# A change to a kernel

A Trainium2 kernel in Tile. Each change is traced through the code before it is run; then its result is given, and at the end why.

## The inputs

From the reference program:

~~~python
D_MODEL = 1024
BATCH = 1
SEQ = 512
DEPTH = 1
MIX_WIDTH = D_MODEL
CONV_CH = MIX_WIDTH // 2
RWKV_CH = MIX_WIDTH - CONV_CH
RWKV_HEAD = 64
RWKV_HEADS = RWKV_CH // RWKV_HEAD
CONV_WIDTH = 31
LORA_W = 64
LORA_A = 64
LORA_G = 128
RWKV_PROJ = 3 * RWKV_CH + LORA_W + LORA_A + LORA_G
IN_PROJ = 2 * CONV_CH + RWKV_PROJ
RWKV_SPLITS = [RWKV_CH, 2 * RWKV_CH, 3 * RWKV_CH, 3 * RWKV_CH + LORA_W, 3 * RWKV_CH + LORA_W + LORA_A]
PEER_HEADS = 8
PEER_NKEYS = 128
PEER_EXPERTS = PEER_NKEYS * PEER_NKEYS
PEER_DQ = 256
PEER_TOPK = 16
PEER_CHUNK = 128
RMS_EPS = 1e-6
LN_EPS = 1e-5
GN_EPS = 64e-5
F32 = jnp.float32
DEPTH_2 = 2
N_A = DEPTH_2 // 2
N_B = DEPTH_2 - N_A
DIFF_HEADS = 8
DIFF_HEAD_DIM = 64
DIFF_V_DIM = 2 * DIFF_HEAD_DIM
DIFF_QK_WIDTH = DIFF_HEADS * 2 * DIFF_HEAD_DIM
DIFF_V_WIDTH = DIFF_HEADS * DIFF_V_DIM
MLA_HEADS = 8
MLA_NOPE = 128
MLA_ROPE = 64
MLA_V = 128
Q_LORA = 384
KV_LORA = 256
D_FF = 4 * D_MODEL
ROPE_THETA = 10000.0
EPS = 1e-6
SUBLN_EPS = 1e-5
def setup_inputs(seed=0):
    out = dict(first_inputs(seed))
    for name, value in second_inputs(seed + 1).items():
        if name != "x":
            out[name + "_2"] = value
    return out
def setup_inputs(seed=0):
    import zlib
    import numpy as np
    out = dict(_drawn_inputs(seed))
    spreads = {}
    factors = {'norm_mix_g': 4.313,
     'conv_ln_w': 4.015,
     'conv_ln_b': 3.507,
     'rwkv_a0': 3.829,
     'rwkv_k_k': 2.708,
     'rwkv_k_a': 2.687,
     'rwkv_gn_w': 7.374,
     'rwkv_gn_b': 3.138,
     'norm_ffn_g': 8.0,
     'attn_norm_g_2': 3.04,
     'lambda_q2_2': 8.0,
     'lambda_k2_2': 6.97,
     'subln_g_2': 4.493,
     'kv_in_norm_g_2': 8.0,
     'kv_norm_g_2': 8.0,
     'q_norm_g_2': 8.0,
     'mlp_norm_g_2': 2.766,
     'final_norm_g_2': 8.018,
     'lambda_q1_2': 6.306,
     'lambda_k1_2': 3.106}
    for name, (base, spread) in spreads.items():
        noise = np.random.default_rng([zlib.crc32(name.encode()), seed]).standard_normal(out[name].shape)
        drawn = base * np.exp(spread * noise) if base else spread * noise
        out[name] = __import__('jax').numpy.asarray(drawn.astype(out[name].dtype))
    for name, factor in factors.items():
        out[name] = (out[name] * factor).astype(out[name].dtype)
    return out
~~~

## The kernel

This version passes the check below. Parts that the changes do not touch are left out, as marked.

~~~python
import math
from contextlib import ExitStack
import numpy as np
import concourse.bass as bass
import concourse.tile as tile
from concourse import mybir
F32 = mybir.dt.float32
F32R = mybir.dt.float32r
BF16 = mybir.dt.bfloat16
I32 = mybir.dt.int32
U32 = mybir.dt.uint32
AF = mybir.ActivationFunctionType
OP = mybir.AluOpType
AX = mybir.AxisListType
PSUM = bass.MemoryType.PSUM
P = 128
S = 512
D = 1024
NT = S // P
CH = 32
EPS = 1e-6
LN_EPS = 1e-5
GN_EPS = 64e-5
# ... lines 24 to 28 left out
def _tables():
    f32 = np.float32
    i = np.arange(P)
    s, t = i[:, None], i[None, :]
    ident = np.eye(P)
    u, w = (i % 32)[:, None], np.arange(32)[None, :]
    near = (u // 16) == (w // 16)
    strict = 1.0 * (u < w)
    incl = 1.0 * (u <= w)
    ndt = -1.0 * (near & (u < w))
    nd = -1.0 * (near & (w < u))
# ... lines 40 to 49 stand in the diff
    cos, sin = np.cos(ang), np.sin(ang)
# ... lines 51 to 58 stand in the diff
ROFF = {}
_o = 0
for _n, _l in ROWS:
    ROFF[_n] = _o
# ... lines 63 to 69 stand in the diff
    COFF[_n] = _o
    _o += _l
NCOLS = _o
def _kcols(w, nc):
    k, n = w.shape
    return w.reshape(k // P, P, n // nc, nc).transpose(2, 1, 0, 3).reshape(n // nc, P, (k // P) * nc)
def _krows(w, kb, nc=512):
    k, n = w.shape
    return w.reshape(k // P // kb, kb, P, n // nc, nc).transpose(3, 0, 2, 1, 4).reshape(-1, P, kb * nc)
def pack(i):
    i = {k: np.asarray(v) for k, v in i.items()}
    a = {}
    cst, rope = _tables()
    a['cst'], a['rope'] = cst, rope
    a['x'] = i['x'].reshape(NT, P, D)
    a['rows'] = np.concatenate([i[n].reshape(-1) for n, _ in ROWS])
    cols = []
    for n, l in COLS:
        v = i[n].reshape(-1)
        if n == 'conv_dw_w':
# ... lines 90 to 92 left out
    a['cols'] = np.concatenate(cols, 1)
# ... lines 94 to 117 left out
    return {k: np.ascontiguousarray(v) for k, v in a.items()}
class K:
    def __init__(self, tc, A, out):
        self.tc, self.nc, self.A, self.out = tc, tc.nc, A, out
    def mark(self, label):
        pass
    def col(self, name, j, n=1):
        o = COFF[name] + j
        return self.cols[:, o:o + n]
    def row_bc(self, tile_ap, name, off, n):
        r = self.A['rows']
        self.nc.sync.dma_start(tile_ap, bass.AP(tensor=r.tensor, offset=r.offset + ROFF[name] + off, ap=[[0, P], [1, n]]))
    def rsqrt(self, a, n, sm):
        nc = self.nc
        y = sm.tile([P, n], F32, name="rsq_y", tag=f"rsq_y{n}")
        i = sm.tile([P, n], I32, name="rsq_i", tag=f"rsq_i{n}")
        t = sm.tile([P, n], F32, name="rsq_t", tag=f"rsq_t{n}")
        nc.vector.tensor_scalar(i, a.bitcast(I32), 1, None, op0=OP.logical_shift_right)
# ... lines 136 to 144 stand in the diff
        ss = sm.tile([P, 1], F32, name="rms_ss", tag="rms_ss")
        nc.scalar.activation(scratch, x, AF.Square, accum_out=ss)
        nc.vector.tensor_scalar(ss, ss, 1.0 / n, eps, op0=OP.mult, op1=OP.add)
        return self.rsqrt(ss, 1, sm)
    def split(self, src, hi, lo):
        self.nc.scalar.activation(hi, src, AF.Copy)
        if lo is not None:
            self.nc.vector.tensor_tensor(lo, src, hi.bitcast(F32), op=OP.subtract)
# ... lines 153 to 162 left out
    def mmx(self, out, l, r, start, stop):
        mm = self.nc.tensor.matmul
        if l[1] is None:
# ... lines 166 to 172 left out
        return tuple(None if z is None else z[ix] for z in parts)
    def to_T(self, src, dst, nk, off, ps_pool=None, tag="B"):
        nc = self.nc
        for k0 in range(0, nk, 4):
            n = min(4, nk - k0)
            ps = (ps_pool or self.psB).tile([P, 4, P], F32, name="tps", tag=tag)
            for k in range(n):
                nc.tensor.transpose(ps[:, k, :], src[:, (k0 + k) * P:(k0 + k + 1) * P], self.ident)
            hi, lo = self.at(dst, slice(None), slice(k0, k0 + n), slice(off, off + P))
            self.split(ps[:, :n, :], hi, lo)
    def act_tile(self, pool, nk, N, tag, parts=True):
# ... lines 184 to 187 left out
    def rows_proj(self, tiles, act, nk, w, ns, nc_, kb, sink, w0=0):
        nkp = nk // kb
        A_ = slice(None)
        for n in ns:
            accs = [self.psA.tile([P, 512], F32, name="acc", tag="A") for _ in tiles]
            for kp in range(nkp):
                wt = self.wload(self.A[w][n * nkp + kp + w0], kb * nc_, act[1] is not None)
                for j in range(len(tiles)):
                    for k in range(kb):
                        kk = kp * kb + k
                        self.mmx(accs[j][:, :nc_], self.at(act, A_, kk, slice(j * P, (j + 1) * P)),
                                 self.at(wt, A_, slice(k * nc_, (k + 1) * nc_)), kk == 0, kk == nk - 1)
            for j, t in enumerate(tiles):
                sink(j, t, n, accs[j][:, :nc_])
    def cols_proj(self, N, act, nk, w, pieces, nc_, sink):
        per = nc_ // P
        A_ = slice(None)
        for pc in pieces:
            wt = self.wload(self.A[w][pc], nk * nc_, act[1] is not None)
            for i in range(per):
                ps = self.psA.tile([P, 512], F32, name="acc", tag="A")
                for k in range(nk):
                    sl = slice(k * nc_ + i * P, k * nc_ + (i + 1) * P)
                    self.mmx(ps[:, :N], self.at(wt, A_, sl), self.at(act, A_, k), k == 0, k == nk - 1)
                sink(pc * per + i, ps[:, :N])
    def setup(self, ctx):
        tc, nc, A = self.tc, self.nc, self.A
        cp = self.cpool = ctx.enter_context(tc.tile_pool(name="consts", bufs=1))
        self.psA = ctx.enter_context(tc.tile_pool(name="psA", bufs=3, space=PSUM))
        self.psB = ctx.enter_context(tc.tile_pool(name="psB", bufs=3, space=PSUM))
        self.psV = ctx.enter_context(tc.tile_pool(name="psV", bufs=1, space=PSUM))
# ... lines 219 to 232 stand in the diff
        nc = self.nc
        sc = pool.tile([P, 8, 32], F32, name="silu_c")
        sg = pool.tile([P, 8], F32, name="sig_c")
        nc.vector.memset(sc, 0.0)
        c = self.col('c', 0, 8)
        nc.scalar.activation(sg, c, AF.Sigmoid)
        nc.vector.tensor_tensor(sc[:, :, 0], sg, c, op=OP.mult)
        self.silu_c = sc
    def ada_round(self, pool, r, sinks):
        nc = self.nc
        ps = self.psA.tile([P, 512], F32, name="ada_ps", tag="A")
        rows = pool.tile([P, 512], F32, name="ada_rows", bufs=1)
        nc.gpsimd.memset(rows, 0.0)
        for j in range(4):
            nc.sync.dma_start(rows[32 * j:32 * j + 1], self.A['ada_b'][4 * r + j:4 * r + j + 1])
        for j in range(4):
            n = 4 * r + j
            for kp in range(4):
                w, _ = self.wload(self.A['ada_w'][4 * n + kp], 1024, False)
                for k in range(2):
                    kk = 2 * kp + k
# ... lines 254 to 259 stand in the diff
            sinks[j](b)
    def affine_sinks(self, a, b, g):
        nc = self.nc
        def sh(h):
            return lambda ps: nc.scalar.activation(b[:, h * 512:(h + 1) * 512], ps, AF.Copy)
        def sc(h):
            sl = slice(h * 512, (h + 1) * 512)
            return lambda ps: nc.vector.scalar_tensor_tensor(a[:, sl], ps, 1.0, g[:, sl], op0=OP.add, op1=OP.mult)
        return [sh(0), sh(1), sc(0), sc(1)]
    def copy_sinks(self, b):
        return [(lambda ps, h=h: self.nc.scalar.activation(b[:, h * 512:(h + 1) * 512], ps, AF.Copy)) for h in range(2)]
    def s1_setup(self, ctx):
        tc, nc, A = self.tc, self.nc, self.A
        pool = lambda n, b=1: ctx.enter_context(tc.tile_pool(name=n, bufs=b))
        self.wpool, self.nraw = pool("w1"), 4
        self.small = pool("small1", 2)
        bp = self.bpool = pool("bc")
# ... lines 277 to 279 left out
        self.gt_mix = bp.tile([P, D], F32, name="gt_mix")
# ... lines 281 to 286 left out
        self.X = bp.tile([P, 4, 64], F32, name="X")
        nc.gpsimd.memset(self.X, 0.0)
        self.carry = bp.tile([P, 14], F32, name="carry")
        nc.gpsimd.memset(self.carry, 0.0)
        self.tail = bp.tile([P, 4, TAPS - 1], F32, name="tail")
        nc.gpsimd.memset(self.tail, 0.0)
        self.omka = bp.tile([P, 4], F32, name="omka")
        nc.vector.tensor_scalar(self.omka, self.col('rwkv_k_a', 0, 4), -1.0, 1.0, op0=OP.mult, op1=OP.add)
        self.ommu = bp.tile([P, 14], F32, name="ommu")
        nc.vector.tensor_scalar(self.ommu, self.col('rwkv_mu', 0, 14), -1.0, 1.0, op0=OP.mult, op1=OP.add)
# ... lines 297 to 303 stand in the diff
    def s1_loads(self):
        nc, A = self.nc, self.A
        self.row_bc(self.a_ffn, 'norm_ffn_g', 0, D)
        self.row_bc(self.gnw, 'rwkv_gn_w', 0, 512)
        self.row_bc(self.gnb, 'rwkv_gn_b', 0, 512)
        nc.sync.dma_start(self.lora, A['lora'])
        nc.sync.dma_start(self.g2, A['g2'])
    def norm_mod(self, x, a, b, u, scr):
# ... lines 312 to 330 stand in the diff
        xs = gp.tile([P, 14, N], F32, name="xs")
        cv = gp.tile([P, 4, TAPS - 1 + N], F32, name="cv")
        nc.vector.tensor_copy(cv[:, :, :TAPS - 1], self.tail)
        gates = {}
        def sink(oc, ps):
            if oc >= 8:
                j = oc - 8
                pc = pool.tile([P, 1 + N], F32, name="pc", bufs=2)
                nc.vector.tensor_copy(pc[:, 0:1], self.carry[:, j:j + 1])
                nc.scalar.activation(pc[:, 1:], ps, AF.Copy)
                d = pool.tile([P, N], F32, name="dsh", bufs=2)
                nc.scalar.activation(d, ps, AF.Copy, scale=self.ommu[:, j:j + 1])
                nc.vector.tensor_copy(self.carry[:, j:j + 1], pc[:, N:])
                nc.vector.scalar_tensor_tensor(xs[:, j, :], pc[:, :N], self.col('rwkv_mu', j), d, op0=OP.mult, op1=OP.add)
                if j == 12:
                    nc.scalar.activation(xs[0:64, 12, :], xs[0:64, 12, :], AF.Tanh)
                elif j == 13:
                    nc.scalar.activation(xs[:, 13, :], xs[:, 13, :], AF.Sigmoid)
            elif oc >= 4:
                gates[oc - 4] = pool.tile([P, N], F32, name="sgb", bufs=2)
                nc.scalar.activation(gates[oc - 4], ps, AF.Sigmoid)
            else:
                nc.vector.tensor_tensor(cv[:, oc, TAPS - 1:], ps, gates[oc], op=OP.mult)
        order = [20, 21] + list(range(8, 20)) + [4, 0, 5, 1, 6, 2, 7, 3]
        self.cols_proj(N, act, 8, 'w_in', order, P, sink)
        nc.vector.tensor_copy(self.tail, cv[:, :, N:])
        return xs, cv
    def s1_out(self, mix, tiles, act):
        nc, pool = self.nc, self.op
        xt = [pool.tile([P, D], F32, name="x1t", tag="x", bufs=2) for _ in tiles]
        for j, t in enumerate(tiles):
            nc.sync.dma_start(xt[j], self.A['x'][t])
        def sink(j, t, n, ps):
            sl = slice(n * 512, (n + 1) * 512)
            tmp = pool.tile([P, 512], F32, name="mo_t", bufs=1)
            nc.vector.tensor_tensor(tmp, ps, self.gt_mix[:, sl], op=OP.mult)
            nc.vector.tensor_tensor(xt[j][:, sl], xt[j][:, sl], tmp, op=OP.add)
        self.rows_proj(tiles, mix, 8, 'w_out', range(2), 512, 2, sink)
        for j, t in enumerate(tiles):
            nc.sync.dma_start(self.x1d[t], xt[j])
            u = pool.tile([P, D], F32, name="u2t", tag="u", bufs=1)
            self.norm_mod(xt[j], self.a_ffn, self.b_ffn, u, u)
            nc.sync.dma_start(self.u2d[t], u)
            self.to_T(u, act, 8, j * P, self.psA, "A")
    def rwkv(self, xs, mix, off):
        nc, pool, psB = self.nc, self.rp, self.psB
        r, k, v = xs[:, 0:4, :], xs[:, 4:8, :], xs[:, 8:12, :]
        TT, TS, STT, ACT, MM = nc.vector.tensor_tensor, nc.vector.tensor_scalar, nc.vector.scalar_tensor_tensor, nc.scalar.activation, nc.tensor.matmul
        HS = [slice(64 * h, 64 * h + 64) for h in range(2)]
        CS = [slice(32 * c, 32 * c + 32) for c in range(4)]
        PR = range(4)
        def arr(tag, *shape):
            return pool.tile([P] + list(shape or (4, P)), F32, name=tag, tag=tag)
        def bank(name, *shape):
# ... lines 385 to 391 stand in the diff
                MM(ps[:, p, :], self.lora[HS[half], p * P:(p + 1) * P], xs[HS[half], 12, :], start=True, stop=True)
            for p in PR:
# ... lines 394 to 407 stand in the diff
        w = arr("w", 4, 4, CH + 1)
        nc.gpsimd.memset(w[:, :, :, 0:1], 1.0)
        clc = cl.rearrange("p a (c s) -> p a c s", s=CH)
        for p in PR:
            ACT(w[:, p, :, 1:], clc[:, p], AF.Exp, scale=-DEC)
        winv = arr("W0")
        ACT(winv, cl, AF.Exp, scale=DEC)
        AR = arr("AR", 4, 2, P)
        for p in PR:
            TT(AR[:, p, 0].rearrange("q (c s) -> q c s", s=CH), kk[:, p].rearrange("q (c s) -> q c s", s=CH), w[:, p, :, :CH], op=OP.mult)
        t4 = arr("W3")
        for p in PR:
            ACT(t4[:, p, :], a[:, p, :], AF.Identity, scale=self.col('rwkv_k_a', p), bias=self.omka[:, p:p + 1])
        TT(kk, kk, a, op=OP.mult)
        beta = kk
        TT(beta, kk, winv, op=OP.mult)
        TT(k, k, t4, op=OP.mult)
        kap = winv
        TT(kap, k, winv, op=OP.mult)
        for p in PR:
            TT(AR[:, p, 1].rearrange("q (c s) -> q c s", s=CH), r[:, p].rearrange("q (c s) -> q c s", s=CH), w[:, p, :, 1:], op=OP.mult)
        rk = arr("W1")
        TT(rk, r, k, op=OP.mult)
        LM = arr("LM", 2, 4, 2, CH)
        S0 = arr("S0", 2, 4, CH)
        NF = arr("NF", 2, 4, 2, CH)
        BM = arr("BM", 2, 4, 96)
# ... lines 435 to 437 left out
        for h, hs in enumerate(HS):
# ... lines 439 to 443 left out
            pf = bank("pf", 4, CH)
# ... lines 445 to 457 left out
        for src, dst, sc in ((v, KV[:, 1], 1.0), (kap, KV[:, 0], 1.0), (AR, RHS[:, :, :, 0:64], -1.0), (beta, BM[:, :, :, 0:64], 1.0)):
# ... lines 459 to 519 left out
        XH = pool.tile([P, 4, 4, 64], F32, name="XH", tag="XH", bufs=1)
        i64 = bc4(cst(C_I64, 64), 64)
        X = self.X
        for c, cs in enumerate(CS):
            ps = bank("gps", 4, 96)
            for p in PR:
                for h, hs in enumerate(HS):
                    MM(ps[hs, p, :], TA[cs, h, p, 0:64], BM[cs, h, p], start=True, stop=True)
            TT(GT[:, c], ps[:, :, 0:64], i64, op=OP.add)
            TT(RT[:, c], ps[:, :, 64:], AR[:, :, 1, cs], op=OP.add)
            xp = bank("xp", 4, 64)
            for p in PR:
                for h, hs in enumerate(HS):
                    MM(xp[hs, p, :], KT[cs, p, hs], VT[cs, p, hs], start=p == 0, stop=False)
                    MM(xp[hs, p, :], BM[cs, h, p, 0:64], TA[cs, h, p, 64:], start=False, stop=False)
            for p in PR:
                for h, hs in enumerate(HS):
                    MM(xp[hs, p, :], GT[hs, c, p], X[hs, p], start=False, stop=p == 3)
            TT(XH[:, c], xp, w[:, :, c, CH:].to_broadcast([P, 4, 64]), op=OP.mult)
            X = XH[:, c]
        for h in range(2):
            ps = bank("yi", 4, 64)
            each(h, lambda p, cs: (
                MM(ps[cs, p, :], LM[cs, h, p, 1], VT[cs, p, HS[h]], start=True, stop=False),
                MM(ps[cs, p, :], BM[cs, h, p, 64:], TA[cs, h, p, 64:], start=False, stop=True)))
            ACT(yi[:, h], ps, AF.Copy)
        y = arr("W2", 4, 2, 64)
        for h, hs in enumerate(HS):
            ps = bank("yp", 4, 64)
            for c, cs in enumerate(CS):
                Xc = XH[:, c - 1] if c else self.X
                for p in PR:
                    MM(ps[cs, p, :], RT[hs, c, p], Xc[hs, p], start=True, stop=True)
# ... lines 553 to 571 stand in the diff
        for p in PR:
            MM(bp[:, 2 * p:2 * p + 2], rk[:, p, :], self.rkc[:, p, :], start=True, stop=True)
        bon = self.small.tile([P, 8], F32, name="bon")
        nc.vector.tensor_copy(bon, bp[:, :8])
        bv = arr("W0", 4, 2, 64)
        TT(bv, VT.rearrange("p a (h i) -> p a h i", i=64),
           bon.rearrange("p (a h) -> p a h", h=2)[:, :, :, None].to_broadcast([P, 4, 2, 64]), op=OP.mult)
        TT(y, y, bv.rearrange("p a h i -> p (a h i)"), op=OP.add)
        gp = bank("g_ps", 512)
        MM(gp, xs[:, 13, :], self.g2, start=True, stop=True)
        TT(y, y, gp, op=OP.mult)
        self.to_T(y, self.at(mix, slice(None), slice(4, 8)), 4, off)
    def conv(self, cv, mix, N):
        nc, pool = self.nc, self.ip
        TT, ACT, MM = nc.vector.tensor_tensor, nc.scalar.activation, nc.tensor.matmul
        acc = pool.tile([P, 4, N], F32, name="cacc")
        for j in range(4):
            o = COFF['conv_dw_w'] + TAPS * j
            nc.vector.tensor_scalar(acc[:, j, :], cv[:, j, 0:N], self.cols[:, o:o + 1], self.col('conv_dw_b', j),
                                    op0=OP.mult, op1=OP.add)
            for w in range(1, TAPS):
                nc.vector.scalar_tensor_tensor(acc[:, j, :], cv[:, j, w:w + N], self.cols[:, o + w:o + w + 1],
                                               acc[:, j, :], op0=OP.mult, op1=OP.add)
        mean = self.psB.tile([P, 512], F32, name="cmean", tag="B")
        for j in range(4):
            MM(mean[:, :N], self.ones, acc[:, j, :], start=j == 0, stop=j == 3)
# ... lines 598 to 600 left out
        sq = mix[0][:, 0:4, :]
        ACT(sq, acc, AF.Square)
        var = self.psB.tile([P, 512], F32, name="cvar", tag="B")
        for j in range(4):
            MM(var[:, :N], self.ones, sq[:, j, :], start=j == 0, stop=j == 3)
        rs = pool.tile([P, N], F32, name="crs", tag="cms")
        nc.vector.tensor_scalar(rs, var[:, :N], 1.0 / 512, LN_EPS, op0=OP.mult, op1=OP.add)
        ACT(rs, rs, AF.Sqrt)
        nc.vector.reciprocal(rs, rs)
        TT(acc, acc, rs[:, None, :].to_broadcast([P, 4, N]), op=OP.mult)
        for j in range(4):
            ACT(mix[0][:, j, :], acc[:, j, :], AF.Silu, scale=self.col('conv_ln_w', j), bias=self.col('conv_ln_b', j))
    def peer_setup(self, ctx):
        tc, nc = self.tc, self.nc
        self.gp = ctx.enter_context(tc.tile_pool(name="gather", bufs=1, side="right"))
        self.psmall = ctx.enter_context(tc.tile_pool(name="psmall", bufs=1, side="right"))
        self.gt_ffn = self.gp.tile([P, D], F32, name="gt_ffn")
# ... lines 618 to 623 left out
        vec.max_index(i[:, 8:16], v[:, 8:16], s)
    def route(self, act, tiles):
        nc, A, pool = self.nc, self.A, self.op
        TT, TS = nc.vector.tensor_tensor, nc.vector.tensor_scalar
        G = len(tiles)
        N = G * P
        v16 = [pool.tile([P, 8, 2, 16], F32, name="v16", tag=f"v16{j}") for j in range(G)]
# ... lines 631 to 636 stand in the diff
            nc.scalar.activation(qT, ps, AF.Copy)
            sk = pool.tile([P, P], F32, name="sk", bufs=3)
            nc.sync.dma_start(sk, A['skT'][:, hp * P:(hp + 1) * P])
            ps2 = self.psA.tile([P, 4, P], F32, name="s_ps", tag="A")
            for j in range(G):
                nc.tensor.matmul(ps2[:, j, :], qT[:, j * P:(j + 1) * P], sk, start=True, stop=True)
            sc = pool.tile([P, G, P], F32, name="sc", bufs=2)
            nc.scalar.activation(sc, ps2[:, :G], AF.Copy)
            for j in range(G):
                self.top16(sc[:, j, :], v16[j][:, h, c, :], i16[j][:, h, c, :])
                if c == 0:
# ... lines 648 to 692 stand in the diff
        z = self.small.tile([P, 8], F32, name="gz")
        nc.vector.tensor_reduce(z, gate, op=OP.add, axis=AX.X)
# ... lines 695 to 701 stand in the diff
    def gather(self, table, idx_col):
        g = self.gp.tile([P, D], F32, name="gath", bufs=5)
        self.nc.gpsimd.indirect_dma_start(out=g, out_offset=None, in_=self.A[table],
                                          in_offset=bass.IndirectOffsetOnAxis(ap=idx_col, axis=0))
        return g
    def peer(self, t, gate, idx, idxT):
        nc = self.nc
        TT = nc.vector.tensor_tensor
        u = self.gp.tile([P, D], F32, name="u2", bufs=1)
        nc.sync.dma_start(u, self.u2d[t])
        hc = self.gp.tile([P, P], F32, name="hc", bufs=2)
        scr = self.gp.tile([P, D], BF16, name="dots")
        for s in range(P):
            g = self.gather('peer_u', idx[:, s:s + 1])
            nc.vector.scalar_tensor_tensor(scr, g, 1.0, u, op0=OP.mult, op1=OP.mult, accum_out=hc[:, s:s + 1])
        nc.scalar.activation(hc, hc, AF.Gelu)
        TT(hc, hc, gate, op=OP.mult)
        ps = self.psV.tile([P, 2, 512], F32, name="pv")
        nc.tensor.transpose(ps[:, 0, :P], hc, self.ident)
        aT = self.gp.tile([P, 4, 32], F32, name="aT", bufs=1)
        nc.scalar.activation(aT, ps[:, 0, :P].rearrange("p (q j) -> p q j", q=4), AF.Copy)
        for r in range(4):
            win = self.gp.tile([P, 4, 8, 32], F32, name="win", bufs=1)
# ... lines 725 to 735 left out
        x = self.gp.tile([P, D], F32, name="xo", tag="gath", bufs=5)
        nc.sync.dma_start(x, self.x1d[t])
        fg = self.gp.tile([P, D], F32, name="fing", tag="u2", bufs=1)
        for n in range(2):
            sl = slice(n * 512, (n + 1) * 512)
            tmp = self.gp.tile([P, 512], F32, name="po_t", tag="win", bufs=1)
            TT(tmp, ps[:, n, :], self.gt_ffn[:, sl], op=OP.mult)
            TT(x[:, sl], x[:, sl], tmp, op=OP.add)
        rstd = self.rms_rstd(x, D, EPS, fg, self.psmall)
        self.row_bc(fg, 'final_g', 0, D)
        nc.vector.scalar_tensor_tensor(x, x, rstd, fg, op0=OP.mult, op1=OP.mult)
        nc.sync.dma_start(self.x2d[t], x)
    def b2_setup(self, ctx):
        tc, nc = self.tc, self.nc
        self.wpool, self.nraw = ctx.enter_context(tc.tile_pool(name="w2", bufs=1)), 3
        self.small = ctx.enter_context(tc.tile_pool(name="small2", bufs=2))
        bp = self.b2c = ctx.enter_context(tc.tile_pool(name="b2c", bufs=1))
# ... lines 753 to 759 left out
        self.caus = bp.tile([P, P], BF16, name="caus")
# ... lines 761 to 771 left out
        self.sg = bp.tile([P, P], F32, name="sg")
# ... lines 773 to 792 left out
    def norm_T(self, pool, tiles, gname, goff, tag="act"):
        nc = self.nc
        N = len(tiles) * P
# ... lines 796 to 798 left out
        for j, t in enumerate(tiles):
            x = self.h[t]
            hn = pool.tile([P, D], F32, name="hn", bufs=2)
            rstd = self.rms_rstd(x, D, EPS, hn)
# ... lines 803 to 805 left out
    def rot(self, pool, ps, t, nh, out):
        nc = self.nc
        TT = nc.vector.tensor_tensor
# ... lines 809 to 816 left out
        TT(o, o, q, op=OP.add)
    def add_sink(self, j, t, n, ps):
        sl = slice(n * 512, (n + 1) * 512)
# ... lines 820 to 831 left out
        ps = self.psB.tile([P, 4, P], F32, name="aT_ps", tag="B")
# ... lines 833 to 838 left out
    def diff_attn(self, pool, tiles):
        nc = self.nc
        N = len(tiles) * P
        TT, TS, STT, ACT, MM = nc.vector.tensor_tensor, nc.vector.tensor_scalar, nc.vector.scalar_tensor_tensor, nc.scalar.activation, nc.tensor.matmul
# ... lines 843 to 845 left out
        def sink(j, t, n, ps):
# ... lines 847 to 854 left out
            dst, off = (qT, j * P) if n < 2 else (kT, t * P)
# ... lines 856 to 860 left out
        for j, t in enumerate(tiles):
            nk = (t + 1) * P
            o = pool.tile([P, 8, P], F32, name="o", tag="hn", bufs=2)
            pp = pool.tile([P, 2, 2, nk], F32, name="pp", tag="pq")
            for h in range(8):
                p = pp[:, h % 2]
                z = self.small.tile([P, 2], F32, name="z", bufs=4)
                for c in range(2):
                    cs = slice(64 * c, 64 * c + 64)
# ... lines 870 to 880 left out
            sq = pool.tile([P, 8, P], F32, name="o2", tag="hn", bufs=2)
# ... lines 882 to 885 left out
            rs = self.rsqrt(ss, 8, self.small)
# ... lines 887 to 890 left out
    def mlp(self, pool, tiles, l):
        nc = self.nc
        N = len(tiles) * P
        act = self.norm_T(pool, tiles, 'mlp_norm_g_2', l * D)
        for b in range(4):
            hT = self.act_tile(pool, 8, N, "big")
# ... lines 897 to 905 left out
    def rms_rows(self, pool, ps, n, g, out):
        scr = pool.tile([P, 512], F32, name="rr_s", tag="rot_t")
        rstd = self.rms_rstd(ps, n, EPS, scr[:, :n])
        self.nc.vector.scalar_tensor_tensor(out, ps, rstd, g, op0=OP.mult, op1=OP.mult)
    def mla(self, pool, tiles):
        nc = self.nc
        N = len(tiles) * P
        TS, ACT, MM = nc.vector.tensor_scalar, nc.scalar.activation, nc.tensor.matmul
        t0 = tiles[0] * P
        act = self.norm_T(pool, tiles, 'kv_in_norm_g_2', 0)
        cT = self.act_tile(pool, 2, N, "pq")
# ... lines 917 to 932 left out
        qcT = self.act_tile(pool, 3, N, "pq")
# ... lines 934 to 950 left out
        for j, t in enumerate(tiles):
# ... lines 952 to 954 left out
            pp = pool.tile([P, 2, nk], F32, name="pp", tag="pq")
            for h in range(8):
                hs = slice(64 * (h % 2), 64 * (h % 2) + 64)
# ... lines 958 to 970 left out
    def final2(self, pool, tiles):
# ... lines 972 to 974 left out
        for t in tiles:
            x = self.h[t]
            hn = pool.tile([P, D], F32, name="hn", bufs=2)
            rstd = self.rms_rstd(x, D, EPS, hn)
# ... lines 979 to 994 left out
def build(tc, A, out, groups=((0,), (1,), (2, 3)), groups2=((0, 1, 2), (3,))):
    with ExitStack() as ctx:
# ... lines 997 to 999 left out
        with ExitStack() as c1:
            k.s1_setup(c1)
            routed = {}
            fs = k.affine_sinks(k.a_ffn, k.b_ffn, k.a_ffn)
            def stage_mid(g, gp, xs, cv):
                N = len(g) * P
                mix = gp.tile([P, 8, N], F32, name="mix", tag="act"), None
                for j, t in enumerate(g):
                    k.mark(f'rwkv{t}')
                    k.rwkv(xs[:, :, j * P:(j + 1) * P], mix, j * P)
                    if j == 0:
                        k.mark(f'conv{g[0]}')
                        k.conv(cv, mix, N)
                return mix
            def stage_out(g, gp, mix):
                N = len(g) * P
                act = gp.tile([P, 8, N], F32, name="act2", tag="act"), None
                k.mark(f'out{g[0]}')
                k.s1_out(mix, g, act)
                k.mark(f'route{g[0]}')
                return k.route(act, g)
            def peer(t):
                k.mark(f'peer{t}')
                k.peer(t, *routed[t])
            def grp(g):
                s = ExitStack()
                gp = s.enter_context(tc.tile_pool(name=f"g{g[0]}", bufs=1))
                return s, gp, (gp.tile([P, 8, len(g) * P], F32, name="act", tag="act"), None)
            k.mark('ada')
            cada = ExitStack()
# ... lines 1030 to 1056 stand in the diff
            peer(0)
            mix1 = stage_mid(groups[1], g1, *x1)
            routed[1], = stage_out(groups[1], g1, mix1)
            peer(1)
            s1.close()
            s0.close()
            s2, g2, act2 = grp(groups[2])
            k.mark('in2')
            k.s1_act(act2, groups[2])
            x2 = k.s1_in(g2, act2, groups[2])
            mix2 = stage_mid(groups[2], g2, *x2)
            routed[2], routed[3] = stage_out(groups[2], g2, mix2)
            s2.close()
        for t in (2, 3):
            k.mark(f'peer{t}')
            k.peer(t, *routed[t])
        k.b2_setup(ctx)
        for tiles in groups2:
            with tc.tile_pool(name="b2", bufs=1) as pool:
# ... lines 1076 to 1089 left out
~~~

## The check

Each version is built for the chip and then run in the instruction-level simulator with its race detector on. The run must end, and the outputs must be finite and agree with the reference within bounds. A version can fail by a data race, a semaphore race, a deadlock, NaN or inf, wrong values, a read of memory that it has not written, or a refusal by the build. The simulator fills memory that was never written with NaN and refuses most reads of bytes that still belong to an earlier tile. Tile gives a tile its slot at its first write; tiles of one tag take their slots in the order in which the code first writes them, while other ready work may be reordered; a deadlock over slots is found when the kernel is built.

## Change 1, to the kernel above

~~~diff
--- before.py
+++ after.py
@@ -40,10 +40,11 @@
     f = 1.0 * (~near & (w < u))
     i32 = 1.0 * (u == w)
     i64 = 1.0 * ((i % 64)[:, None] == np.arange(64)[None, :])
-    blk = 1.0 * ((s // 64) == (t // 64))
+    hsum = 1.0 * ((i // 64)[:, None] == np.arange(32)[None, :])
+    hbc = 1.0 * ((i % 32)[:, None] == (i // 64)[None, :])
     caus = np.where(t <= s, 0.0, NEG)
     io16 = np.broadcast_to(np.arange(16)[None, :], (P, 16)) * 1.0
-    cst = np.concatenate([ident, strict, incl, ndt, incl, nd, f, i32, i64, blk, caus, io16], 1).astype(f32)
+    cst = np.concatenate([ident, strict, incl, ndt, incl, nd, f, i32, i64, hsum, hbc, caus, io16], 1).astype(f32)
     pos = np.arange(S, dtype=f32)
     inv = f32(10000.0) ** (-np.arange(0, 64, 2, dtype=f32) / f32(64))
     ang = (pos[:, None] * inv[None, :]).astype(f32)
@@ -51,8 +52,8 @@
     rope = np.concatenate([cos, cos, -sin, sin], 1).astype(f32)
     rope = rope.reshape(NT, P, P).transpose(1, 0, 2).reshape(P, NT * P)
     return cst, np.ascontiguousarray(rope)
-C_ID, C_LM, C_ND, C_I32, C_I64, C_BLK, C_CAUS, C_IO, NCST = 0, 128, 256, 320, 352, 416, 544, 672, 688
-ROWS = [('norm_mix_g', 1024), ('norm_ffn_g', 1024), ('final_g', 1024), ('rwkv_gn_w', 512), ('rwkv_gn_b', 512),
+C_ID, C_LM, C_ND, C_I32, C_I64, C_HS, C_HB, C_CAUS, C_IO, NCST = 0, 128, 256, 320, 352, 416, 448, 576, 704, 720
+ROWS = [('norm_ffn_g', 1024), ('final_g', 1024), ('rwkv_gn_w', 512), ('rwkv_gn_b', 512),
         ('attn_norm_g_2', 2048), ('mlp_norm_g_2', 2048), ('kv_in_norm_g_2', 1024), ('final_norm_g_2', 1024),
         ('kv_norm_g_2', 256), ('q_norm_g_2', 384), ('subln_g_2', 128), ('lambda_q1_2', 64), ('lambda_k1_2', 64),
         ('lambda_q2_2', 64), ('lambda_k2_2', 64)]
@@ -63,7 +64,7 @@
     _o += _l
 NROWS = _o
 COLS = [('rwkv_mu', 14), ('rwkv_w0', 4), ('rwkv_a0', 4), ('rwkv_k_k', 4), ('rwkv_k_a', 4), ('rwkv_r_k', 4),
-        ('conv_dw_b', 4), ('conv_ln_w', 4), ('conv_ln_b', 4), ('c', 8), ('conv_dw_w', 124)]
+        ('conv_dw_b', 4), ('conv_ln_w', 4), ('conv_ln_b', 4), ('c', 8), ('norm_mix_g', 8), ('conv_dw_w', 124)]
 COFF = {}
 _o = 0
 for _n, _l in COLS:
@@ -136,9 +137,8 @@
         nc.vector.tensor_scalar(y.bitcast(I32), i, -1.0, float(0x5f3759df), op0=OP.mult, op1=OP.add)
         for _ in range(4):
             nc.vector.tensor_tensor(t, y, y, op=OP.mult)
-            nc.vector.tensor_tensor(t, t, a, op=OP.mult)
-            nc.vector.tensor_scalar(t, t, -0.5, 1.5, op0=OP.mult, op1=OP.add)
-            nc.vector.tensor_tensor(y, y, t, op=OP.mult)
+            nc.vector.scalar_tensor_tensor(t, t, -0.5, a, op0=OP.mult, op1=OP.mult)
+            nc.vector.scalar_tensor_tensor(y, t, 1.5, y, op0=OP.add, op1=OP.mult)
         return y
     def rms_rstd(self, x, n, eps, scratch, sm=None):
         nc, sm = self.nc, sm or self.small
@@ -219,14 +219,12 @@
         dp = self.dpool = ctx.enter_context(tc.tile_pool(name="scratch", bufs=1, space=bass.MemoryType.DRAM))
         self.x1d = [dp.tile([P, D], F32, name=f"x1d{t}") for t in range(NT)]
         self.u2d = [dp.tile([P, D], F32, name=f"u2d{t}") for t in range(NT)]
-        self.u1d = {t: dp.tile([P, D], F32, name=f"u1d{t}") for t in range(1, NT)}
         self.x2d = [dp.tile([P, D], F32, name=f"x2d{t}") for t in range(NT)]
         self.cols = cp.tile([P, NCOLS], F32, name="cols")
         nc.sync.dma_start(self.cols, A['cols'])
         self.cst = cp.tile([P, NCST], F32, name="cst")
         nc.sync.dma_start(self.cst, A['cst'])
         self.ident = self.cst[:, C_ID:C_ID + P]
-        self.blk = self.cst[:, C_BLK:C_BLK + P]
         self.ones = cp.tile([P, P], F32, name="ones")
         nc.vector.memset(self.ones, 1.0)
     def ada_setup(self, pool):
@@ -254,6 +252,8 @@
                     nc.tensor.matmul(ps[32 * j:32 * j + 32, :], self.silu_c[:, kk, :], w[:, k * 512:(k + 1) * 512],
                                      start=kk == 0, stop=kk == 7)
         nc.vector.tensor_tensor(rows, rows, ps, op=OP.add)
+        if sinks is None:
+            return rows
         for j in range(4):
             b = self.psA.tile([P, 512], F32, name="ada_bc", tag="A")
             nc.tensor.matmul(b, self.ones[32 * j:32 * j + 1, :], rows[32 * j:32 * j + 1, :], start=True, stop=True)
@@ -297,7 +297,7 @@
         self.rkc = bp.tile([P, 4, 2], F32, name="rkc")
         for h in range(2):
             nc.vector.tensor_tensor(self.rkc[:, :, h], self.col('rwkv_r_k', 0, 4),
-                                    self.blk[:, 64 * h:64 * h + 1].to_broadcast([P, 4]), op=OP.mult)
+                                    self.cst[:, C_HS + h:C_HS + h + 1].to_broadcast([P, 4]), op=OP.mult)
         self.msk = bp.tile([P, 512], F32, name="msk")
         nc.gpsimd.memset(self.msk, 1.0)
         nc.gpsimd.memset(self.msk.rearrange("p (c s) -> p c s", s=CH)[:, :, 0:1], 0.0)
@@ -312,19 +312,36 @@
         rstd = self.rms_rstd(x, D, EPS, scr)
         self.nc.vector.scalar_tensor_tensor(u, x, rstd, a, op0=OP.mult, op1=OP.mult)
         self.nc.vector.tensor_tensor(u, u, b, op=OP.add)
-    def s1_norm(self, t):
-        x = self.op.tile([P, D], F32, name="nx", tag="x", bufs=2)
-        self.nc.sync.dma_start(x, self.A['x'][t])
-        u = self.op.tile([P, D], F32, name="nu", tag="u", bufs=1)
-        self.norm_mod(x, self.a_mix, self.b_mix, u, u)
-        if t in self.u1d:
-            self.nc.sync.dma_start(self.u1d[t], u)
-        return u
+    def mix_cols(self, rows):
+        nc = self.nc
+        ps = self.psA.tile([P, 4, 4, 32], F32, name="mc_ps", tag="A")
+        for q in range(4):
+            nc.tensor.transpose(ps[:, q].rearrange("p a b -> p (a b)"), rows[:, q * P:(q + 1) * P], self.ident)
+        v = ps.rearrange("p q j s -> p j q s")
+        self.b_mix = self.bpool.tile([P, 2, 4], F32, name="b_mix")
+        self.a_mix = self.bpool.tile([P, 2, 4], F32, name="a_mix")
+        nc.vector.tensor_copy(self.b_mix, v[:, 0:2, :, 0])
+        nc.vector.scalar_tensor_tensor(self.a_mix, v[:, 2:4, :, 0], 1.0, self.col('norm_mix_g', 0, 8).rearrange("p (j q) -> p j q", j=2),
+                                       op0=OP.add, op1=OP.mult)
     def s1_act(self, act, tiles):
+        nc = self.nc
         for j, t in enumerate(tiles):
-            u = self.op.tile([P, D], F32, name="nl", tag="x", bufs=2)
-            self.nc.sync.dma_start(u, self.u1d[t])
-            self.to_T(u, act, 8, j * P, self.psA, "A")
+            x = self.op.tile([P, D], F32, name="nx", tag="x", bufs=2)
+            nc.sync.dma_start(x, self.A['x'][t])
+            u = self.op.tile([P, D], F32, name="nu", tag="u", bufs=1)
+            rstd = self.rms_rstd(x, D, EPS, u)
+            nc.vector.tensor_scalar(u, x, rstd, None, op0=OP.mult)
+            for k0 in range(2):
+                ps = self.psA.tile([P, 4, P], F32, name="tps", tag="A")
+                for k in range(4):
+                    nc.tensor.transpose(ps[:, k, :], u[:, (4 * k0 + k) * P:(4 * k0 + k + 1) * P], self.ident)
+                for k in range(4):
+                    a, b = self.a_mix[:, k0, k:k + 1], self.b_mix[:, k0, k:k + 1]
+                    dst = act[0][:, 4 * k0 + k, j * P:(j + 1) * P]
+                    if k0:
+                        nc.vector.tensor_scalar(dst, ps[:, k, :], a, b, op0=OP.mult, op1=OP.add)
+                    else:
+                        nc.scalar.activation(dst, ps[:, k, :], AF.Identity, scale=a, bias=b)
     def s1_in(self, gp, act, tiles):
         nc, pool = self.nc, self.ip
         N = len(tiles) * P
@@ -385,7 +402,7 @@
             return psB.tile([P] + list(shape or (4, P)), F32, name=name, tag="B")
         def cst(o, n):
             return self.cst[:, o:o + n]
-        sg, a, kk, rinv = arr("W0"), arr("W1"), arr("W2"), arr("W3")
+        sg, a, rinv = arr("W0"), arr("W1"), arr("W3")
         for half, dst, b in ((0, sg, 'rwkv_w0'), (1, a, 'rwkv_a0')):
             ps = bank("lo_ps")
             for p in PR:
@@ -394,14 +411,19 @@
                 ACT(dst[:, p, :], ps[:, p, :], AF.Sigmoid, bias=self.col(b, p))
         for p in PR:
             ACT(rinv[:, p, :], k[:, p, :], AF.Square, scale=self.col('rwkv_k_k', p))
-        ps = bank("kk_ps", 512)
-        MM(ps, self.blk, rinv.rearrange("p a n -> p (a n)"), start=True, stop=True)
-        rv = rinv.rearrange("p a n -> p (a n)")
-        TS(rv, ps, 1e-24, None, op0=OP.max)
-        ACT(rv, rv, AF.Sqrt)
-        nc.vector.reciprocal(rv, rv)
+        nrm = pool.tile([P, P], F32, name="nrm", tag="nrm")
+        ps = bank("kk_ps")
+        for p, cs in enumerate(CS):
+            MM(ps[cs, 0, :], cst(C_HS, 32), rinv[:, p, :], start=True, stop=True)
+        TS(nrm, ps[:, 0, :], 1e-24, None, op0=OP.max)
+        ACT(nrm, nrm, AF.Sqrt)
+        nc.vector.reciprocal(nrm, nrm)
+        rps = bank("rn_ps")
+        for p, cs in enumerate(CS):
+            MM(rps[:, p, :], self.cst[cs, C_HB:C_HB + P], nrm[cs, :], start=True, stop=True)
+        kk = arr("W2")
         for p in PR:
-            STT(kk[:, p, :], k[:, p, :], self.col('rwkv_k_k', p), rinv[:, p, :], op0=OP.mult, op1=OP.mult)
+            STT(kk[:, p, :], k[:, p, :], self.col('rwkv_k_k', p), rps[:, p, :], op0=OP.mult, op1=OP.mult)
         cl = arr("W3")
         nc.vector.tensor_tensor_scan(cl.rearrange("p a n -> p (a n)"), self.msk, sg.rearrange("p a n -> p (a n)"), 0.0,
                                      op0=OP.mult, op1=OP.add)
@@ -553,19 +575,17 @@
             TT(y[:, :, h, :], ps, yi[:, h], op=OP.add)
         nc.gpsimd.tensor_copy(self.X, X)
         y3, y = y.rearrange("q p h i -> q (p h) i"), y.rearrange("q p h i -> q (p h i)")
-        def bc(z):
-            return z[:, :, None].to_broadcast([P, 8, 64])
-        m = self.small.tile([P, 8], F32, name="gn_m")
-        nc.vector.tensor_reduce(m, y3, op=OP.add, axis=AX.X)
-        TS(m, m, 1.0 / 64, None, op0=OP.mult)
-        TT(y3, y3, bc(m), op=OP.subtract)
-        sq = pool.tile([P, 512], F32, name="gn_sq", tag="W3")
-        ACT(sq, y, AF.Square)
+        st = self.small.tile([P, 8, 6], F32, name="gn_st")
+        mv = self.small.tile([P, 8, 2], F32, name="gn_mv")
+        for i in range(8):
+            nc.vector.bn_stats(st[:, i, :], y3[:, i, :])
+        for i in range(8):
+            nc.vector.bn_aggr(mv[:, i, :], st[:, i, :])
         vv = self.small.tile([P, 8], F32, name="gn_v")
-        nc.vector.tensor_reduce(vv, sq.rearrange("p (h i) -> p h i", i=64), op=OP.add, axis=AX.X)
-        TS(vv, vv, 1.0 / 64, GN_EPS, op0=OP.mult, op1=OP.add)
+        TS(vv, mv[:, :, 1], GN_EPS, None, op0=OP.add)
         rs = self.rsqrt(vv, 8, self.small)
-        TT(y3, y3, bc(rs), op=OP.mult)
+        for i in range(8):
+            TS(y3[:, i, :], y3[:, i, :], mv[:, i, 0:1], rs[:, i:i + 1], op0=OP.subtract, op1=OP.mult)
         TT(y, y, self.gnw, op=OP.mult)
         TT(y, y, self.gnb, op=OP.add)
         bp = bank("bon_ps", 512)
@@ -631,6 +651,8 @@
         i16 = [pool.tile([P, 8, 2, 16], U32, name="i16", tag=f"i16{j}") for j in range(G)]
         best = [pool.tile([P, 8, 16], F32, name="best", tag=f"best{j}") for j in range(G)]
         pos = [pool.tile([P, 8, 16], U32, name="pos", tag=f"pos{j}") for j in range(G)]
+        ids = [pool.tile([P, 2, P], F32, name="ids", tag=f"ids{j}") for j in range(G)]
+        idx = [self.gp.tile([P, P], I32, name=f"idx{t}") for t in tiles]
         def sink(hp, ps):
             h, c = hp // 2, hp % 2
             qT = pool.tile([P, N], F32, name="qTr", bufs=2)
@@ -648,45 +670,46 @@
                     continue
                 v0, v1 = v16[j][:, h, 0], v16[j][:, h, 1]
                 cand = pool.tile([P, 112], F32, name="cand", bufs=2)
-                for i0, i1, n in ((0, 4, 16), (4, 16, 4)):
-                    TT(cand[:, 16 * i0 if i0 == 0 else 64:64 if i0 == 0 else 112].rearrange("p (i j) -> p i j", j=n),
-                       v0[:, i0:i1, None].to_broadcast([P, i1 - i0, n]), v1[:, None, :n].to_broadcast([P, i1 - i0, n]), op=OP.add)
+                for o, i0, i1, n in ((0, 0, 4, 16), (64, 4, 16, 4)):
+                    m = i1 - i0
+                    TT(cand[:, o:o + m * n].rearrange("p (i j) -> p i j", j=n),
+                       v0[:, i0:i1, None].to_broadcast([P, m, n]), v1[:, None, :n].to_broadcast([P, m, n]), op=OP.add)
                 self.top16(cand, best[j][:, h, :], pos[j][:, h, :])
+                if h % 2:
+                    hs = slice(h - 1, h + 1)
+                    self.decode(pool, i16[j][:, hs], pos[j][:, hs], ids[j][:, :, 16 * (h - 1):16 * (h + 1)],
+                                idx[j][:, 16 * (h - 1):16 * (h + 1)])
         self.cols_proj(N, act, 8, 'w_q', range(16), P, sink)
-        return [self.decode(pool, t, v16[j], i16[j], best[j], pos[j]) for j, t in enumerate(tiles)]
-    def decode(self, pool, t, v16, i16, best, pos):
+        return [self.gates(pool, t, best[j], ids[j], idx[j]) for j, t in enumerate(tiles)]
+    def decode(self, pool, i16, pos, ids, idx):
         nc = self.nc
         TT, TS = nc.vector.tensor_tensor, nc.vector.tensor_scalar
-        i16f = pool.tile([P, 8, 2, 16], F32, name="i16f")
+        pp = pos.rearrange("p h k -> p (h k)")
+        i16f = pool.tile([P, 2, 2, 16], F32, name="i16f")
         nc.vector.tensor_copy(i16f, i16)
-        pf = pool.tile([P, 2, P], F32, name="pf")
-        pi = pool.tile([P, 4, P], U32, name="pi", tag="mo_t", bufs=1)
-        pp = pos.rearrange("p h k -> p (h k)")
-        big = pool.tile([P, P], F32, name="big")
+        big = pool.tile([P, 32], F32, name="big")
         TS(big, pp, 63.5, None, op0=OP.is_gt)
+        pi = pool.tile([P, 4, 32], U32, name="pi")
         for n, (sh, op) in enumerate(((4, OP.logical_shift_right), (15, OP.bitwise_and), (2, OP.logical_shift_right), (3, OP.bitwise_and))):
             TS(pi[:, n], pp, sh, None, op0=op)
-        pq = pool.tile([P, 4, P], F32, name="pq", tag="x", bufs=2)
+        pq = pool.tile([P, 4, 32], F32, name="pq")
         nc.vector.tensor_copy(pq, pi)
         TS(pq[:, 2], pq[:, 2], -12.0, None, op0=OP.add)
         TT(pq[:, 2:4], pq[:, 2:4], pq[:, 0:2], op=OP.subtract)
-        TT(pq[:, 2:4], pq[:, 2:4], big[:, None, :].to_broadcast([P, 2, P]), op=OP.mult)
-        TT(pf, pq[:, 0:2], pq[:, 2:4], op=OP.add)
-        ids = pool.tile([P, 2, P], F32, name="ids")
-        io = self.cst[:, C_IO:C_IO + 16]
-        B4 = [P, 4, 16, 16]
+        TT(pq[:, 2:4], pq[:, 2:4], big[:, None, :].to_broadcast([P, 2, 32]), op=OP.mult)
+        TT(pq[:, 0:2], pq[:, 0:2], pq[:, 2:4], op=OP.add)
+        oh = pool.tile([P, 2, 2, 16, 16], F32, name="oh", tag="u", bufs=1)
+        o3 = oh.rearrange("p c h s k -> p (c h s) k")
+        TT(o3, pq[:, 0:2].rearrange("p c n -> p (c n)")[:, :, None].to_broadcast([P, 64, 16]),
+           self.cst[:, None, C_IO:C_IO + 16].to_broadcast([P, 64, 16]), op=OP.is_equal)
         for c in range(2):
-            for hh in range(2):
-                sl = slice(64 * hh, 64 * hh + 64)
-                oh = pool.tile([P, 64, 16], F32, name="oh", tag="u", bufs=1)
-                TT(oh, pf[:, c, sl, None].to_broadcast([P, 64, 16]), io[:, None, :].to_broadcast([P, 64, 16]), op=OP.is_equal)
-                o4 = oh.rearrange("p (h s) k -> p h s k", h=4)
-                TT(o4, o4, i16f[:, 4 * hh:4 * hh + 4, c, None, :].to_broadcast(B4), op=OP.mult)
-                nc.vector.tensor_reduce(ids[:, c, sl], oh, op=OP.add, axis=AX.X)
-        idf = pool.tile([P, P], F32, name="idf")
-        nc.vector.scalar_tensor_tensor(idf, ids[:, 0, :], float(P), ids[:, 1, :], op0=OP.mult, op1=OP.add)
-        idx = self.gp.tile([P, P], I32, name=f"idx{t}")
-        nc.vector.tensor_copy(idx, idf)
+            TT(oh[:, c], oh[:, c], i16f[:, :, c, None, :].to_broadcast([P, 2, 16, 16]), op=OP.mult)
+        nc.vector.tensor_reduce(ids, oh.rearrange("p c h s k -> p c (h s) k"), op=OP.add, axis=AX.X)
+        nc.vector.scalar_tensor_tensor(ids[:, 0], ids[:, 0], float(P), ids[:, 1], op0=OP.mult, op1=OP.add)
+        nc.vector.tensor_copy(idx, ids[:, 0])
+    def gates(self, pool, t, best, ids, idx):
+        nc = self.nc
+        TT = nc.vector.tensor_tensor
         gate = self.gp.tile([P, 8, 16], F32, name=f"gate{t}")
         TT(gate, best, best[:, :, 0:1].to_broadcast([P, 8, 16]), op=OP.subtract)
         nc.scalar.activation(gate, gate, AF.Exp)
@@ -695,7 +718,7 @@
         nc.vector.reciprocal(z, z)
         TT(gate, gate, z[:, :, None].to_broadcast([P, 8, 16]), op=OP.mult)
         ps = self.psA.tile([P, 4, P], F32, name="idt_ps", tag="A")
-        nc.tensor.transpose(ps[:, 0, :], idf, self.ident)
+        nc.tensor.transpose(ps[:, 0, :], ids[:, 0, :], self.ident)
         idxT = self.gp.tile([P, P], I32, name=f"idxT{t}")
         nc.vector.tensor_copy(idxT, ps[:, 0, :])
         return gate.rearrange("p h k -> p (h k)"), idx, idxT
@@ -1030,27 +1053,18 @@
             ap = cada.enter_context(tc.tile_pool(name="ada", bufs=1, side="right"))
             k.ada_setup(ap)
             s0, g0, act0 = grp(groups[0])
-            with tc.tile_pool(name="mixg", bufs=1) as mp:
-                k.a_mix = mp.tile([P, D], F32, name="a_mix")
-                k.b_mix = mp.tile([P, D], F32, name="b_mix")
-                k.row_bc(k.a_mix, 'norm_mix_g', 0, D)
-                k.ada_round(ap, 0, k.affine_sinks(k.a_mix, k.b_mix, k.a_mix))
-                k.mark('norm0')
-                k.to_T(k.s1_norm(0), act0, 8, 0, k.psA, "A")
-                k.mark('in0')
-                x0 = k.s1_in(g0, act0, groups[0])
-                k.mark('norm')
-                for t in range(1, NT):
-                    k.s1_norm(t)
+            k.mix_cols(k.ada_round(ap, 0, None))
+            k.mark('in0')
+            k.s1_act(act0, groups[0])
+            x0 = k.s1_in(g0, act0, groups[0])
             s1, g1, act1 = grp(groups[1])
             k.s1_loads()
             mix0 = stage_mid(groups[0], g0, *x0)
-            k.mark('ada')
-            k.ada_round(ap, 1, k.copy_sinks(k.gt_mix) + fs[:2])
             k.mark('in1')
             k.s1_act(act1, groups[1])
             x1 = k.s1_in(g1, act1, groups[1])
             k.mark('ada')
+            k.ada_round(ap, 1, k.copy_sinks(k.gt_mix) + fs[:2])
             k.ada_round(ap, 2, fs[2:] + k.copy_sinks(k.gt_ffn))
             cada.close()
             routed[0], = stage_out(groups[0], g0, mix0)
~~~

### Trace

1. Hunks in order.
- Tables: `blk` becomes `hsum` (32 columns) and `hbc` (128); `norm_mix_g` moves from ROWS to COLS.
- `rsqrt`: four ops per iteration become three.
- `setup`: `u1d` and `self.blk` removed.
- `ada_round`: early `return rows`.
- `rkc` reads `C_HS + h`.
- `s1_norm` replaced by `mix_cols` (psA, tag A) and a new `s1_act` (tags x, u, A).
- `rwkv`: norm through `kk_ps`, `nrm`, `rn_ps` (psB, tag B); group norm by `bn_stats`/`bn_aggr`.
- `route`/`decode`: decode per head pair; `ids`, `idx` allocated early; new `gates`.
- `build`: pool `mixg` removed; ada round 1 moved after `s1_in` of group 1.

2. Offsets. ident 0..128; four 32-wide masks 128..256; nd, f 256..320; i32 320; i64 352; hsum 416..448; hbc 448..576; caus 576..704; io16 704..720. These equal the new constants. `C_IO` is used by name where printed; a use of `self.blk` or `a_mix` in left-out lines (277 to 286 and others) cannot be seen. `norm_mix_g` has 1024 values, 8 columns like `c`; the packing lines 90 to 92 are left out.

3. `rsqrt`. t = y·y; t = (t·−0.5)·a; y = (t + 1.5)·y. That is y(1.5 − 0.5·a·y²), the old Newton step. Both inputs start at partition 0.

4. `rkc`. Old `blk[:, 64h]` is 1 where s//64 == h; `hsum[:, h]` is 1 where i//64 == h. Identical values.

5. `mix_cols`. `rows` is zeroed by `memset`, partition 32j gets `ada_b`, and `rows + ps` covers all 128 partitions, each quadrant written by its 32-column matmul. Partition 32j holds piece j. The old sinks were sh(0), sh(1), sc(0), sc(1), so j = 0, 1 are shift halves and j = 2, 3 scale halves. The transpose gives ps[p, q, 32j+s] = rows[32j+s, 128q+p]; `v[:, j, q, 0]` is piece j, element 128q+p, feature 512(j%2)+128q+p. In `s1_act`, block 4·k0+k holds feature 512·k0+128k+p and reads `a_mix[:, k0, k]`. The gain column 4j+q is the same feature. The tile is 4·128·4 = 2048 bytes, one bank; four transposes overwrite disjoint columns and nothing accumulates.

Slot question: `ada_rows` has bufs=1. Its readers are the four transposes, written before round 1's `memset`, and they need only a psA slot, so the slot is released without a cycle.

6. `s1_act`. `rms_rstd(x, D, EPS, u)` writes u as scratch, then u = x·rstd. (x·rstd)·a + b applied after the transpose equals the old `norm_mod`. For k0 = 0 only ScalarE reads the bank, for k0 = 1 only VectorE, each from its own tile. Scale and bias are SBUF pointers of one dtype. `act[1]` is None in `grp`, so no low part is lost. Tag u (one slot) in written order: nu(0), nu(1), u2t(0), four oh, u2t(1), four oh, nu(2), nu(3), u2t(2), u2t(3), eight oh. Each tile's readers are written before the next tile's first write.

7. Norm of kk. `MM(ps[cs, 0, :], hsum, rinv[:, p, :])` has K = 128, M = 32: partition 32p+m holds the sum over head half m for m = 0, 1 and zero for m ≥ 2. All 128 partitions × 128 columns are written before `TS` reads `ps[:, 0, :]`. These are column tiles on four quadrants, and the Trainium skill, PSUM — Partial Sum Buffer, states that different column tiles may share a bank. Zero rows become max(0, 1e-24), sqrt 1e-12, reciprocal 1e12: finite, and multiplied by 0 in `hbc`. Then out[m, n] = Σ_u hbc[32p+u, m]·nrm[32p+u, n] picks u = m//64, the right head. The values are correct.

8. The bank of `rps`. `bank("rn_ps")` has the default shape [128, 4, 128] fp32, 2048 bytes, one bank. The loop:
- p = 0: operands on partitions 0..31, row tile 0, output bytes 0..511, partitions 0..127.
- p = 1: partitions 32..63, row tile 32, bytes 512..1023.
- p = 2: row tile 64, bytes 1024..1535.
- p = 3: row tile 96, bytes 1536..2047.

Four row tiles write the same bank on all four quadrants. Is anything between them? All four wait on the one `reciprocal(nrm, nrm)` and are then ready together; no instruction of another engine stands between, and the first reader, `STT(kk...)`, comes after the loop. The same skill page states that different row tiles cannot access one bank at once, that software must synchronise them, and that such writes into one bank × quadrant raise the collision error at four or more columns; here each has 128. The Trainium skill, TensorE: Matmul & The Clock Gate, states that matmuls in distinct row groups run concurrently, starting about 4 ns apart, so program order does not separate them. Tile gives two TensorE instructions queue order only.

Does the earlier code mix row tiles without harm? `MM(ps[cs, p, :], LM[cs, ...])` in "yi" changes row tile and quadrant together, so each row tile keeps its own quadrant. "xp" does likewise with hs for the GT term, and "yp" and "lo_ps" take one bank per half. `ada_bc` takes a new tile per j. "gps" writes both hs from one row tile cs. None puts two row tiles on one bank × quadrant; `rn_ps` does. This is an unordered PSUM bank conflict, first met in `rwkv` for tile 0.

9. Group norm. `bn_stats` writes 6 values per head over 64 elements, `bn_aggr` gives mean and variance, all eight written before `mv[:, :, 1]` is read. The final `TS` uses two fp32 pointer scalars. The Trainium skill does not say how the variance is normalised; a population variance matches the old 1/64.

10. Decode. `cand` offsets (0, 64 wide) and (64, 48 wide) equal the old slices. Decode runs at c == 1 with h = 1, 3, 5, 7, when heads h−1 and h have `i16` and `pos` written. For pos = 64: (16 − 12, 0) = (4, 0); for 111: (27 − 12, 3) = (15, 3). `oh` is 2·2·16·16·4 = 4096 bytes, the size of tag u. Columns 0..31, 32..63, 64..95, 96..127 of `ids` and `idx` are all filled before `gates` transposes `ids[:, 0, :]`, which holds 128·id0 + id1. The `ids{j}` slot is freed by that transpose before the next group's first write.

11. Reorder in `build`. `gt_mix` and `b_ffn` come from round 1 and are first read in `s1_out`, still later. SBUF loses `mixg` (8 KiB) and gains about 0.6 KiB in `nrm`, `a_mix`, `b_mix`; `idx` is first written earlier. The total cannot be formed.

12. Weighing. The arithmetic closes in steps 2 to 7 and 9 to 11. A refusal from space or from left-out names is possible but shown by no printed line. The conflict of step 8 has no ordering on any schedule and comes in the first `rwkv` call. The forecast is a data race on the `rn_ps` bank between row tiles.

Verdict before the run: it fails with a data race (chance of passing: 17 in 100).

### Result

The version failed with a data race.

~~~text
PsumBankConflict: PSUM bank conflict (core 0): PE WRITE(rn_ps_672) and the earlier PE WRITE(rn_ps_672) both use PSUM bank 3, partitions 0-31, and nothing orders them: the earlier instruction is PE instruction #233 and engine PE is only synchronized with PE instructions through #232. PSUM collision: two Tensor Engine matmuls from different row tiles (stationary operands at SBUF partitions 0 and 32, tiling mode 32x128) write the same PSUM bank quadrant (partitions 0-127 and 0-127) without ordering. The PE array runs different row tiles of one tiling mode concurrently; on trn2 this is NRT error 1004 (PSUM_COLLISION) at 4 or more fp32 columns per matmul and silently wrong sums at 1-2 columns.
Prior Instruction I-673 :  PE Matmult wait:S[DVE_49]>=132 out=[dt.float32@rn_ps_672_set:[[512, 128], [1, 128]]] in=[dt.float32@nrm_663_set:[[128, 32], [1, 128]], dt.float32@cst_83_set+448:[[720, 32], [1, 128]]] start_tensor_calc=True stop_tensor_calc=True tile_size=(32, 128) tile_position=(0, 0) 
Current Instruction I-674 :  PE Matmult out=[dt.float32@rn_ps_672_set+128:[[512, 128], [1, 128]]] in=[dt.float32@nrm_663_set+4096:[[128, 32], [1, 128]], dt.float32@cst_83_set+23488:[[720, 32], [1, 128]]] start_tensor_calc=True stop_tensor_calc=True tile_size=(32, 128) tile_position=(32, 0) 
~~~

## Trying a fix

Step 8 of the trace found this fault. I-673 and I-674 are the matmuls for p = 0 and p = 1 into rn_ps_672, bank 3, at tile positions (0, 0) and (32, 0). A repair can keep unordered row tiles in separate banks, with a wait before any reuse.

~~~diff
--- before.py
+++ after.py
@@ -419,10 +419,9 @@
         ACT(nrm, nrm, AF.Sqrt)
         nc.vector.reciprocal(nrm, nrm)
-        rps = bank("rn_ps")
+        kk = arr("W2")
         for p, cs in enumerate(CS):
-            MM(rps[:, p, :], self.cst[cs, C_HB:C_HB + P], nrm[cs, :], start=True, stop=True)
-        kk = arr("W2")
-        for p in PR:
-            STT(kk[:, p, :], k[:, p, :], self.col('rwkv_k_k', p), rps[:, p, :], op0=OP.mult, op1=OP.mult)
+            rps = bank("rn_ps", P)
+            MM(rps, self.cst[cs, C_HB:C_HB + P], nrm[cs, :], start=True, stop=True)
+            STT(kk[:, p, :], k[:, p, :], self.col('rwkv_k_k', p), rps, op0=OP.mult, op1=OP.mult)
         cl = arr("W3")
         nc.vector.tensor_tensor_scan(cl.rearrange("p a n -> p (a n)"), self.msk, sg.rearrange("p a n -> p (a n)"), 0.0,
~~~

Each row tile now writes its own psB tile. With three slots, a bank is reused only after the STT that read its earlier tile, so a VectorE wait separates the two matmuls. Each STT stands before the next allocation, so four tiles on three slots make no cycle. Banks and SBUF space do not grow, and the products are unchanged. The residual risk is a later fault that the first one hid, in group norm, decode or expert selection through changed rounding. Chance of passing: 84 in 100.

The patched version passed the check.

The run passed, so the repaired `rn_ps` loop and the values downstream stay within bounds; it was not run on a chip. The patch cures the fault and keeps the change, giving up only that all four matmuls can be queued before the first `STT`. "a bank is reused only after the STT" is too wide: earlier tiles of tag B are also `lo_ps`, read by `ACT`, and `kk_ps`, read by `TS`.

## Why change 1 failed

The rule stands in the message and in the Trainium skill, PSUM — Partial Sum Buffer: different row tiles of one tiling mode may not write one bank × quadrant together. Before the change the norm was one matmul of `self.blk` with contraction 128, which has no row tiling. On a chip (not run) the message gives error 1004 from four columns per matmul, and these have 128.

The trace in hindsight. Step 8 decided it, with the cause and bank that the message reports.

Step 5 holds one false phrase: `ada_rows`' "readers are the four transposes". `tensor_tensor(rows, rows, ps, ...)` reads it too, earlier, so the slot argument survives.

Step 8's "None puts two row tiles on one bank × quadrant" is false as well. In "xp" the `KT` and `BM` terms are sliced by `cs` (32 partitions) and the `GT` term by `hs` (64 partitions), and both write the same `xp[hs, p, :]`. Those differ in tiling mode, while the message's rule is for row tiles of one mode, so the finding on `rn_ps` stands.

The failing run showed that the build accepted the space and the left-out names, doubted in steps 2, 11 and 12, but it stopped in the first `rwkv` call. The patched version ran to the end, with outputs that bear out the values of steps 9 and 10 within the bounds. Steps 2 and 5 rested on left-out packing lines, step 9 on a guess about the variance, and the "yi", "gps" and "xp" comparisons of step 8 on operands, and for "yi" the helper `each`, defined in left-out lines.

To carry over. When new matmuls slice their operands at different 32-partition starts, list each one's output bank and quadrants. Two row tiles of one tiling mode that write the same quadrant of one PSUM bank with neither a wait nor an explicit drain between them have queue order only, and they can collide.
